# A change to a kernel

A Trainium2 kernel in raw Bass. Each change is traced through the code before it is run; then its result is given, and at the end why.

## The inputs

From the reference program:

~~~python
D_MODEL = 1024
BATCH = 1
SEQ = 256
DEPTH = 2
N_MIXERS = 2
PLE_DIM = 256
FFN_HIDDEN = ((8 * D_MODEL // 3 + 255) // 256) * 256
DA_HEADS = 8
DA_HEAD_DIM = D_MODEL // (2 * DA_HEADS)
Q_BLOCK = 128
NA_HEADS = 16
NA_HEAD_DIM = D_MODEL // NA_HEADS
GRID_W = 64
NA_KR = 8
NA_KC = 16
NORM_EPS = 1e-6
SUBLN_EPS = 1e-5
DEPTH_2 = 1
N_META = 16
D_MIX = D_MODEL
HEAD_DIM = 64
D_ATTN = D_MIX // 2
N_ATTN_HEADS = D_ATTN // HEAD_DIM
D_CONV = D_MIX - D_ATTN
N_CONV_GROUPS = D_CONV // HEAD_DIM
CONV_WIDTH = 3
D_FF = 4 * D_MODEL
EPS = 1e-5
NEG_INF = -1e30
D_IN_PROJ = 3 * D_ATTN + N_ATTN_HEADS + 3 * D_CONV
_drawn_inputs = setup_inputs
def setup_inputs(seed=0):
    out = dict(first_inputs(seed))
    for name, value in second_inputs(seed + 1).items():
        if name != "x":
            out[name + "_2"] = value
    return out
def setup_inputs(seed=0):
    import zlib
    import numpy as np
    out = dict(_drawn_inputs(seed))
    spreads = {}
    factors = {'norm_ple': 4.416,
     'da_lambda_k1': 8.0,
     'da_lambda_q2': 8.0,
     'out_norm_g_2': 3.834,
     'norm_mlp_g_2': 3.586,
     'final_norm_g_2': 2.697}
    for name, (base, spread) in spreads.items():
        noise = np.random.default_rng([zlib.crc32(name.encode()), seed]).standard_normal(out[name].shape)
        drawn = base * np.exp(spread * noise) if base else spread * noise
        out[name] = __import__('jax').numpy.asarray(drawn.astype(out[name].dtype))
    for name, factor in factors.items():
        out[name] = (out[name] * factor).astype(out[name].dtype)
    return out
~~~

## The kernel

This version passes the check below. Parts that the changes do not touch are left out, as marked.

~~~python
import math
from contextlib import ExitStack
import concourse.bass as bass
from concourse import mybir
ALU = mybir.AluOpType
ACT = mybir.ActivationFunctionType
F32 = mybir.dt.float32
F32R = mybir.dt.float32r
I32 = mybir.dt.int32
AX_X = mybir.AxisListType.X
P = 128
D = 1024
S = 256
TB = S // P
META = 16
T = META + S
KD = D // P
X0 = 64
XP = X0 + S
UNIT = 2048
# ... lines 21 to 26 stand in the diff
EPS_HEAD = 1e-5
EPS_2 = 1e-5
HEAD_SCALE = 0.125
MASKED = -1e30
GRID = 64
KR, KC = 8, 16
NEAR = 384
RUN = 5 * 31 + 64
class Order:
    def __init__(self, sem, keys):
        self.sem = sem
        self.place = {k: n + 1 for n, k in enumerate(keys)}
        assert len(self.place) == len(keys)
    def nth(self, *key):
        return self.place[key]
def two_blocks_kernel(nc, t, out):
    ctx = ExitStack()
    with ctx:
        def sb(name, shape, dt=F32):
            return ctx.enter_context(nc.sbuf_tensor(name, shape, dt))
        def sem(name):
            return ctx.enter_context(nc.semaphore(name))
        units = []
# ... lines 50 to 62 left out
        PARTS = [("q", 0), ("k", 0), ("v", 0), ("k", 1), ("v", 1), ("q", 2), ("k", 2), ("v", 2), ("q", 3), ("k", 3), ("v", 3)]
        first = {}
# ... lines 65 to 98 left out
        for kh in range(2):
# ... lines 100 to 113 left out
        wh = sb("wh", [P, RING, UNIT], F32R)
        wl = sb("wl", [P, RING, UNIT], F32R)
        h = sb("h", [P, TB, D])
        hn = sb("hn", [P, TB, D])
        xh = sb("xh", [P, KD, XP], F32R)
        xl = sb("xl", [P, KD, XP], F32R)
# ... lines 120 to 130 left out
        ident = sb("ident", [P, P])
        ones = sb("ones", [P, P])
        stat = sb("stat", [P, 48])
        rstd = sb("rstd", [P, 24])
# ... lines 135 to 139 left out
        r_cols = sb("r_cols", [P, T])
# ... lines 141 to 146 left out
        lam = sb("lam", [P, 4])
        gain_rows = sb("gain_rows", [KD, P])
        gain_cols = sb("gain_cols", [P, KD])
# ... lines 150 to 158 left out
        bank = [ctx.enter_context(nc.psum_tensor(f"bank{i}", [P, 512], F32)) for i in range(8)]
# ... lines 160 to 163 left out
        near = b_reg[:, :].rearrange("p (h m) -> p h m", h=16)
# ... lines 165 to 168 left out
        lams = pt[:, 0, 0:256].rearrange("p (v d) -> p v d", v=4)
        lam_out = pt[:, 0, 256:320]
        sub_col = sb("sub_col", [P, 1])
        dist_i = b_reg[:, 8 * NEAR:9 * NEAR].bitcast(I32)
        dist_f = b_reg[:, 9 * NEAR:10 * NEAR]
        dist_n = b_reg[:, 10 * NEAR:11 * NEAR]
        meta_gain = v_reg[0:META, 0:D]
# ... lines 176 to 195 left out
        diag = pt[:, 1, 0:S]
        head_g = p_in[:, :]
        wf_h = ah[:, :].rearrange("p (k m) -> p k m", k=KD)
        wf_l = al[:, :].rearrange("p (k m) -> p k m", k=KD)
        meta_s = k_reg[0:META, 0:D]
        meta_n = k_reg[0:META, D:2 * D]
        def tok(b):
            return slice(X0 + b * P, X0 + (b + 1) * P)
        NORMS = ["mix0", "ffn0", "ple0", "mix1", "ffn1", "ple1", "fin1", "mix2", "ffn2", "fin2"]
        BC = [(b, c) for b in range(2) for c in range(2)]
# ... lines 206 to 212 stand in the diff
                TURNS += [(f"ple{l}", *k) for k in CB]
        SQ, NRM = [], []
        for n in NORMS:
# ... lines 216 to 218 left out
            elif n != "mix2":
                SQ += [(n, *k) for k in (BC if n == "mix0" else CB)]
                NRM += [(n, *k) for k in (CB if n in LATER + ["fin2"] else BC)] if n != "mix0" else []
            if n == "mix0":
                SQ.append(("meta", 0, 0))
                NRM.append(("meta", 0, 0))
        ATT = [(l, i) for l in range(3) for i in range(16)]
        ITS = [(l, j, b) for l in range(3) for j in range(ffn_shape[l][0]) for b in range(2)]
        s_raw = [sem(f"raw_landed{i}") for i in range(RAW)]
        s_hi = sem("unit_hi")
        s_lo = sem("unit_lo")
        s_used = sem("unit_used")
        sumsq = Order(sem("sumsq"), SQ)
# ... lines 232 to 241 stand in the diff
        q_ready = Order(sem("q_ready"), [(l, c) for l in range(2) for c in (0, 2, 3)])
        q_scaled = Order(sem("q_scaled"), [(1, 0), (1, 2), (1, 3), (2, 0), (2, 1)])
        diag_ready = Order(sem("diag_ready"), [("mix0",), ("mix1",), ("mix2",)])
        r_spread = Order(sem("r_spread"), [("mix0",), ("mix1",), ("mix2",)])
        r_ready = Order(sem("r_ready"), [("mix0",), ("mix1",), ("mix2",)])
# ... lines 247 to 282 left out
        a_hi = Order(sem("a_hi"), ITS)
        a_lo = Order(sem("a_lo"), ITS)
        s_dve = sem("dve_own")
# ... lines 286 to 294 stand in the diff
        s_meta = sem("meta_landed")
        s_small = sem("small_landed")
        s_lamv = sem("lambda_landed")
        s_emb = sem("emb_landed")
        s_bv = sem("bias_v_landed")
        s_rpb = sem("rpb_landed")
        s_late = sem("late_landed")
# ... lines 302 to 307 stand in the diff
        s_fdone = sem("f_product_done")
        s_fabs = sem("f_abs_ready")
        s_fe = sem("f_exp_ready")
# ... lines 311 to 332 left out
        s_store = sem("stored")
        def used(eng, u):
            eng.wait_ge(s_used, u + 1)
# ... lines 336 to 348 stand in the diff
        def up_bank(j, b):
            return bank[2 * b] if j == 0 else bank[4 + b]
        def pp_bank(b, n):
# ... lines 352 to 373 left out
        def _(sp):
            def load_x(c):
                cols = slice(512 * c, 512 * c + 512)
                for b in range(TB):
                    sp.dma_start(h[:, b, cols], t["x"][0].rearrange("(b p) n -> p b n", p=P)[:, b, cols]).then_inc(s_x[c], 16)
            load_x(0)
            for i in range(NU):
                if i >= RAW:
# ... lines 382 to 390 stand in the diff
                for c0, c1, src in units[i]:
                    sp.dma_start(dst[:, :, c0:c1], src).then_inc(s_raw[i % RAW], 16)
            for c in range(2):
                for b in range(TB):
                    sp.wait_ge(s_final[b], c + 1)
                    cols = slice(512 * c, 512 * c + 512)
                    sp.dma_start(out[0].rearrange("(b p) n -> p b n", p=P)[:, b, cols], hn[:, b, cols]).then_inc(s_store, 16)
            sp.wait_ge(s_store, 16 * 2 * TB)
# ... lines 399 to 405 stand in the diff
            own = [0]
            def link(ins):
                own[0] += 1
                ins.then_inc(s_pool, 1)
                pool.wait_ge(s_pool, own[0])
# ... lines 411 to 413 left out
            def load_gain(n):
                if n >= 3:
                    wait(pool, normed, NORMS[n - 2], 1, 1)
                pool.dma_start(gains[:, n % 2, :], gain_of[n].partition_broadcast(P)).then_inc(s_gain[n % 2], 16)
            link(nc.gpsimd.memset(ident[:, :], 0.0))
            nc.gpsimd.affine_select(out=ident[:, :], in_=ident[:, :], compare_op=ALU.not_equal, fill=1.0, base=0,
                                    pattern=[[-1, P]], channel_multiplier=1).then_inc(s_ident, 1)
            nc.gpsimd.iota(dist_i, pattern=[[-1, NEAR]], base=P, channel_multiplier=1).then_inc(s_dist, 1)
            pool.dma_start(meta_s, t["meta_tokens_2"]).then_inc(s_meta, 16)
            pool.dma_start(meta_gain, t["norm_mix_g_2"][0].partition_broadcast(META)).then_inc(s_meta, 16)
# ... lines 424 to 430 stand in the diff
            with nc.allow_non_contiguous_dma("biases and convolution weights, a few KB"):
                pool.dma_start(sub_col[:, :], t["da_subln"][0].rearrange("(p o) -> p o", o=1)).then_inc(s_small, 16)
                pool.dma_start(bias_q[:, :], t["na_b_qkv"][0, 0:2 * D].rearrange("(g p) -> p g", p=P)).then_inc(s_small, 16)
# ... lines 434 to 437 left out
                for at in (0, 64):
                    pool.dma_start(bf[at:at + 8, :], t["b_f_2"].rearrange("a h -> h a")).then_inc(s_small, 16)
# ... lines 440 to 455 left out
            for r in range(2):
                for c in range(GRID):
                    src = bass.AP(tensor=rpb.tensor, offset=(5 - r) * 31 + KC - 1 - c, ap=[[15 * 31, 16], [1, RUN]])
                    row = GRID * r + c
                    pool.dma_start(runs[row:row + 1, :].rearrange("p (h x) -> p h x", h=16),
                                   src.unsqueeze(0)).then_inc(s_rpb, 16)
# ... lines 462 to 465 left out
            for n, hd in enumerate([*range(8, 16), *range(8)]):
# ... lines 467 to 470 left out
                nc.gpsimd.tensor_tensor(near[:, hd, :].rearrange("p (j c) -> p j c", c=GRID), windows,
                                        grid_mask[:, :].unsqueeze(1).to_broadcast([P, 6, GRID]),
                                        ALU.add).then_inc(s_near, 1)
            pool.wait_ge(s_near, 16)
            load_gain(4)
            wait(pool, turned, "mix1", 1, 1)
# ... lines 477 to 503 left out
            wait(pool, r_ready, "mix2")
# ... lines 505 to 519 left out
        def _(act):
            own = [0]
            split = [0]
            def link(ins):
                own[0] += 1
                ins.then_inc(s_act, 1)
                act.wait_ge(s_act, own[0])
            def split_to(n):
                while split[0] < min(n, NU):
                    i = split[0]
                    act.wait_ge(s_raw[i % RAW], landed[i])
                    if i >= RING:
                        used(act, i - RING)
                    nc.scalar.activation(wh[:, i % RING, :], raw[:, i % RAW, :], ACT.Copy).then_inc(s_hi, 1)
                    split[0] += 1
            def square(name, b, c, junk, src=h):
                i = 4 * NORMS.index(name) + 2 * b + c
                nc.scalar.activation(junk, src[:, b, 512 * c:512 * c + 512], ACT.Square, scale=D ** -0.5,
                                     accum_out=stat[:, i:i + 1]).then_inc(sumsq.sem, 1)
            def squares_and_turns(stage, name, c):
                for b in range(TB):
                    i = 2 * c + b
                    wait(act, added, stage, c, b)
                    square(name, b, c, prob[:, i, :] if i < 3 else pt[:, 0, :])
                    turn_hi(name, b, c)
            def turn_hi(name, b, c):
                wait(act, turned, name, b, c)
                if name == "att0":
                    act.wait_ge(s_small, 16 * 9)
                nc.scalar.activation(xh[:, 4 * c:4 * c + 4, tok(b)],
                                     turn_bank(name, b, c)[:, :].rearrange("p (k s) -> p k s", k=4),
                                     ACT.Copy, scale=sub_col[:, 0:1] if name == "att0" else 1.0).then_inc(turned_hi.sem, 1)
# ... lines 552 to 600 stand in the diff
                g, b = s // 2, s % 2
                wait(act, shifted, l, s)
                if l < 2:
                    for m in range(2):
                        ins = nc.scalar.activation(prob[:, s % 3, 256 * m:256 * m + 256], prob[:, s % 3, 256 * m:256 * m + 256],
                                                   ACT.Exp, scale=-1.0, bias=row_neg[:, s % 3, m:m + 1],
                                                   accum_out=row_sum[:, b, 2 * g + m:2 * g + m + 1])
                    ins.then_inc(exped.sem, 1)
                else:
                    n = META + P * (b + 1)
                    nc.scalar.activation(prob_2(s, n), prob_2(s, n), ACT.Exp, scale=-1.0,
                                         bias=row_neg[:, s % 4, 0:1],
                                         accum_out=row_sum[:, b, g:g + 1]).then_inc(exped.sem, 1)
            def copy_turned(l, i):
# ... lines 615 to 620 left out
                nc.scalar.activation(pt[:, i % 2, 0:n], bank[6][:, 0:n], ACT.Copy).then_inc(p_copied.sem, 1)
            def attention_step(l, s):
# ... lines 623 to 629 left out
                if l == 0 and 0 <= e < 16 and e % 4 == 3:
                    g = e // 4
                    wait(act, valued, 0, e)
                    nc.scalar.activation(hn[:, :, 256 * g:256 * g + 256],
                                         bank[7][:, :].rearrange("p (b n) -> p b n", b=TB), ACT.Copy).then_inc(o_out0.sem, 1)
# ... lines 635 to 639 left out
                    for b in range(TB):
                        for m in range(2):
                            at, col = P * (2 * b + m), 4 * b + 2 * (g % 2) + m
# ... lines 643 to 651 stand in the diff
                for j in range(n_it):
                    u = first["up", l, j]
                    if j == 0:
# ... lines 655 to 657 left out
                    for b in range(TB):
# ... lines 659 to 664 left out
                        if l < 2:
                            ins = nc.scalar.activation(e_s[:, b, 0:256], up_bank(j, b)[:, 0:256], ACT.Tanh,
                                                       scale=r_half[:, LATER.index(name), b:b + 1])
# ... lines 668 to 671 left out
                    for b in range(TB):
                        wait(act, a_turned, l, j, b)
                        nc.scalar.activation(ah[:, 0:256 * kt].rearrange("p (k s) -> p k s", s=S)[:, :, b * P:(b + 1) * P],
                                             bank[6 + b][:, 0:kt * P].rearrange("p (k s) -> p k s", s=P),
                                             ACT.Copy).then_inc(a_hi.sem, 1)
                split_to(first["down", l, n_it - 1] + dn + 3)
            for l in range(LAYERS):
# ... lines 679 to 686 left out
                def head_norms(c, b):
                    wait(act, head_root, c)
                    for m in range(4):
                        dst = hn[:, b, 512 * c + P * m:512 * c + P * (m + 1)]
                        at = 8 * c + 4 * b + m
                        ins = nc.scalar.activation(dst, dst, ACT.Copy, scale=hst[:, at:at + 1])
                    ins.then_inc(heads0.sem, 1)
                def v_copy(c):
                    used(act, first["v", 0, c])
                    cols = slice(256 * c, 256 * c + 256)
                    for b in range(TB):
                        ins = nc.scalar.activation(v_s[:, b, cols], part_bank("v", c)[:, S * b:S * b + S], ACT.Copy,
                                                   scale=rstd[:, b:b + 1])
# ... lines 700 to 706 stand in the diff
                nc.scalar.activation(ah[:, 512:1024], bank[6][:, :], ACT.Copy).then_inc(emb_hi.sem, 1)
                if l == 0:
                    wait(act, turned, "meta", 0, 0)
                    nc.scalar.activation(xh[:, :, X0 - META:X0], bank[7][:, 0:P].rearrange("p (k s) -> p k s", k=KD),
                                         ACT.Copy).then_inc(turned_hi.sem, 1)
# ... lines 712 to 747 left out
                wait(act, sumsq, f"ffn{l}", 1, 1)
# ... lines 749 to 753 left out
                for n in range(2):
# ... lines 755 to 759 left out
                    for b in range(TB):
# ... lines 761 to 764 left out
                        else:
                            used(act, u + 1)
                            wait(act, sumsq, name, 1, 1)
                        if n == 1:
                            wait(act, added, f"gt{l}", 0, b)
                        nc.scalar.activation(prob[:, b, :], bank[2 * b + 1 if n == 0 else 4 + b][:, :], ACT.Tanh,
                                             scale=r_half[:, LATER.index(name), b:b + 1]).then_inc(gate_e.sem, 1)
# ... lines 772 to 776 left out
                    if l == 1:
                        for b in range(TB):
                            wait(act, normed, "fin1", b, n)
                            at = 2 * T + 512 * (2 * n + b)
# ... lines 781 to 807 left out
            nc.scalar.activation(f_e, f_e, ACT.Exp, scale=-1.0).then_inc(s_fe, 1)
# ... lines 809 to 811 left out
            nc.scalar.activation(kx[64:72, 0:8:2, :], f_c[64:72, :].unsqueeze(1).to_broadcast([8, 4, T]),
                                 ACT.Copy).then_inc(s_kcum, 1)
# ... lines 814 to 828 left out
            for i in range(2):
                act.wait_ge(s_ynormed, i + 1)
                nc.scalar.activation(xh[:, 4 + 2 * i:6 + 2 * i, X0:XP], y_s[:, 2 * i:2 * i + 2, :],
                                     ACT.Copy).then_inc(turned_hi.sem, 1)
# ... lines 833 to 839 left out
            for c in range(2):
                cols = slice(512 * c, 512 * c + 512)
                wait(act, normed, "fin2", 1, c)
                nc.scalar.activation(hn[:, 1, cols], hn[:, 1, cols], ACT.Copy,
                                     scale=rstd[:, 19:20]).then_inc(s_final[1], 1)
        @block.tensor
        def _(pe):
            def unit(u):
                pe.wait_ge(s_lo, split_count(u))
                return wh[:, u % RING, :], wl[:, u % RING, :]
# ... lines 850 to 854 left out
            def x_of(k, cols):
                return xh[:, k, cols], xl[:, k, cols]
# ... lines 857 to 867 stand in the diff
                wait(pe, normed, name, b, c)
                turn(name, b, c)
# ... lines 870 to 872 left out
            def tokens_unit(u, kh, banks, name, first_kh, last_kh, cols=(tok(0), tok(1)), signal=None, fine=False):
                w_hi, w_lo = (w.rearrange("p (k n) -> p k n", k=4) for w in unit(u))
# ... lines 875 to 887 left out
            def features_unit(u, kh, dst, shared, cols, name, fine=False, free=None, signal=None):
                w_hi, w_lo = (w.rearrange("p (k n) -> p k n", k=4) for w in unit(u))
                for b in range(TB):
                    need(name, b, kh)
                for m in range(4):
# ... lines 893 to 901 left out
                    elif signal and kh == 1:
                        ins.then_inc(signal, 1)
                    if fine or m % 2 == 1:
                        yield
            def first_unit(steps, name, spots):
# ... lines 907 to 925 stand in the diff
                    pass
            def spread_root(name, dst):
                wait(pe, diag_ready, name)
                pe.wait_ge(s_ident, 3)
                nc.tensor.matmul(dst[:, 0:S], ones[:, :], diag, start=True, stop=True).then_inc(r_spread.sem, 1)
            def pair(first_bank):
                return lambda m: bank[first_bank + m // 2][:, 256 * (m % 2):256 * (m % 2) + 256]
# ... lines 933 to 956 left out
            def apply(l, s):
# ... lines 958 to 977 left out
                if 0 <= i < 16:
# ... lines 979 to 991 left out
                    elif l == 1:
                        for m in range(2):
                            hd = 2 * g + m
# ... lines 995 to 1008 left out
            def feed_forward(l):
# ... lines 1010 to 1027 left out
                for j in range(1, n_it + 1):
# ... lines 1029 to 1037 left out
                    for d in range(dn):
                        w_hi, w_lo = (w.rearrange("p (k n) -> p k n", k=2) for w in unit(first["down", l, j - 1] + d))
# ... lines 1040 to 1056 left out
            def meta_turn():
                wait(pe, normed, "meta", 0, 0)
                for k in range(KD):
                    ins = nc.tensor.transpose(bank[7][:, META * k:META * k + META], meta_n[:, k * P:(k + 1) * P],
                                              ident[0:META, 0:META])
                ins.then_inc(turned.sem, 1)
            pe.wait_ge(s_ident, 1)
            for l in range(LAYERS):
                mix = f"mix{l}"
# ... lines 1066 to 1082 stand in the diff
                    dst = part_bank(part, c)
                    at = PARTS.index((part, c))
# ... lines 1085 to 1096 stand in the diff
                            else:
                                ins = three(dst[:, half], (w_hi[:, k, i * P:(i + 1) * P], w_lo[:, k, i * P:(i + 1) * P]),
                                            x_of(k, x_cols), i == 0 and k == 0, k == KD - 1)
                        if i == 1:
                            ins.then_inc(s_used, 1)
                        yield
                u = first["q", l, 0]
                if l == 0:
                    first_pair(x_cols)
# ... lines 1106 to 1113 stand in the diff
                for b in range(TB):
                    for k in range(2):
                        ins = nc.tensor.transpose(bank[6][:, S * k + b * P:S * k + (b + 1) * P],
                                                  p_s[:, b, k * P:(k + 1) * P], ident[:, :])
# ... lines 1118 to 1148 left out
                run(tokens_unit(first["wo", l] + 2, 1, (bank[0], bank[2]), f"att{l}", 0, 1, signal=summed.sem))
                last = tokens_unit(first["wo", l] + 3, 1, (bank[1], bank[3]), f"att{l}", 0, 1, signal=summed.sem)
# ... lines 1151 to 1155 left out
                w_hi, w_lo = (w.rearrange("p (k n) -> p k n", k=2) for w in unit(first["pp", l]))
# ... lines 1157 to 1255 left out
        def _(dve):
            own = [0]
            split = [0]
            def link(ins):
                own[0] += 1
                ins.then_inc(s_dve, 1)
                dve.wait_ge(s_dve, own[0])
            def split_to(n):
                while split[0] < min(n, NU):
                    i = split[0]
                    dve.wait_ge(s_hi, split_count(i))
                    nc.vector.tensor_tensor(wl[:, i % RING, :], raw[:, i % RAW, :],
                                            wh[:, i % RING, :].bitcast(F32), ALU.subtract).then_inc(s_lo, 1)
                    split[0] += 1
            def inv_root(y, x, signal=None):
                rows, n = x.shape
                m, t_ = root_m[0:rows, 0:n], root_t[0:rows, 0:n]
                nc.vector.tensor_scalar(m, x, -0.5, None, ALU.mult)
                link(nc.vector.tensor_scalar(y.bitcast(I32), x.bitcast(I32), -0.5, float(0x5F3759DF), ALU.mult, ALU.add))
                for step in range(3):
                    if n == 1:
                        link(nc.vector.scalar_tensor_tensor(out=t_, in0=y, scalar=m, in1=y, op0=ALU.mult, op1=ALU.mult))
                    else:
                        link(nc.vector.tensor_tensor(t_, y, y, ALU.mult))
                        link(nc.vector.tensor_tensor(t_, t_, m, ALU.mult))
                    ins = nc.vector.scalar_tensor_tensor(out=y, in0=t_, scalar=1.5, in1=y, op0=ALU.add, op1=ALU.mult)
                    if signal and step == 2:
                        ins.then_inc(signal, 1)
                    else:
                        link(ins)
            def gain_there(i):
                dve.wait_ge(s_gain[i % 2], 16 * ((i + 1) // 2))
            def row_roots(name, eps, signal=None):
                i = NORMS.index(name)
                wait(dve, sumsq, name, 1, 1)
                parts = stat[:, 4 * i:4 * i + 4].rearrange("p (b c) -> p b c", b=TB)
                link(nc.vector.scalar_tensor_tensor(out=root_x[:, 0:2], in0=parts[:, :, 0], scalar=eps, in1=parts[:, :, 1],
                                                    op0=ALU.add, op1=ALU.add))
                r_ = rstd[:, 2 * i:2 * i + 2]
                inv_root(r_, root_x[:, 0:2], signal)
                return r_
# ... lines 1297 to 1309 left out
            def diagonal(name, r_):
                for b in range(TB):
                    ins = nc.vector.tensor_scalar(diag[:, b * P:(b + 1) * P], ident[:, :], r_[:, b:b + 1], None, ALU.mult)
                ins.then_inc(diag_ready.sem, 1)
# ... lines 1314 to 1400 left out
            def head_sums(g):
                wait(dve, head_sq, 2, g)
                for b in range(TB):
                    at = 8 * b + 4 * g
# ... lines 1405 to 1430 left out
            def feed_forward(l):
# ... lines 1432 to 1434 left out
                for j in range(n_it):
# ... lines 1436 to 1453 left out
                    for b in range(TB):
                        wait(dve, a_hi, l, j, b)
                        v = (slice(None), slice(None), slice(b * P, (b + 1) * P))
                        nc.vector.tensor_tensor(al[:, 0:256 * kt].rearrange("p (k s) -> p k s", s=S)[v],
                                                bank[6 + b][:, 0:kt * P].rearrange("p (k s) -> p k s", s=P),
                                                ah[:, 0:256 * kt].bitcast(F32).rearrange("p (k s) -> p k s", s=S)[v],
                                                ALU.subtract).then_inc(a_lo.sem, 1)
                u = first["down", l, n_it - 1] + dn
                split_to(u + 3)
                def done(n, b):
                    if (n, b) == (1, 1):
                        used(dve, u - 1)
# ... lines 1466 to 1528 stand in the diff
                                                   r_cols[:, META:T].unsqueeze(1).to_broadcast([P, 2, S]), ALU.mult)
                def q_over_rms(c):
                    used(dve, first["q", l, c] + (1 if c == 0 else 0))
                    wait(dve, r_ready, f"mix{l}")
                    for i in range(2 if c == 0 else 1):
                        src = bank[i] if c == 0 else part_bank("q", c)
                        g = 2 * c + 2 * i
                        if l == 1:
                            ins = over_rms(q_t, g, src)
                        else:
                            ins = nc.vector.scalar_tensor_tensor(out=q_t[:, g:g + 2, :],
                                                                 in0=src[:, :].rearrange("p (g s) -> p g s", g=2),
                                                                 scalar=HEAD_SCALE,
                                                                 in1=r_cols[:, META:T].unsqueeze(1).to_broadcast([P, 2, S]),
                                                                 op0=ALU.mult, op1=ALU.mult)
                    ins.then_inc((q_ready if l == 0 else q_scaled).sem, 1)
                def k_out(c):
                    used(dve, first["k", l, c])
                    ins = over_rms(k_t, 2 * c, part_bank("k", c))
                    if l == 1:
                        link(ins)
                        for m in range(2 * c, 2 * c + 2):
                            ins = nc.vector.tensor_scalar(k_t[:, m, :], k_t[:, m, :], bias_q[:, 8 + m:9 + m], None, ALU.add)
                    ins.then_inc(k_ready.sem, 1)
                def v_out(c):
# ... lines 1554 to 1557 left out
                    src = part_bank("v", c)[:, :].rearrange("p (b n) -> p b n", b=TB)
                    dve.wait_ge(s_bv, 16)
                    for b in range(TB):
                        at = 2 * NORMS.index("mix1") + b
                        ins = nc.vector.scalar_tensor_tensor(out=v_s[:, b, cols], in0=src[:, b, :], scalar=rstd[:, at:at + 1],
# ... lines 1563 to 1572 stand in the diff
                if l == 0:
# ... lines 1574 to 1580 stand in the diff
                    for s in steps:
                        attention_step(l, s)
# ... lines 1583 to 1585 left out
                    if slot % 2 == 1:
                        {"q": q_over_rms, "k": k_out, "v": v_out}[part](c)
# ... lines 1588 to 1607 left out
                for n in range(2):
# ... lines 1609 to 1613 left out
                    for b in range(TB):
# ... lines 1615 to 1620 left out
                        nc.vector.tensor_tensor(h[:, b, 512 * n:512 * n + 512], h[:, b, 512 * n:512 * n + 512],
                                                prob[:, b, :], ALU.add).then_inc(added.sem, 1)
# ... lines 1623 to 1625 left out
                        else:
                            scale_half("fin1", b, n, dst=w1)
                            wait(dve, normed, "fin1", b, n)
# ... lines 1629 to 1635 left out
                else:
                    wait(dve, sumsq, "mix2", 1, 1)
# ... lines 1638 to 1755 left out
LAM_INIT = 0.8 - 0.6 * math.exp(-0.3 * 0)
LATER = ["ffn0", "ple0", "mix1", "ffn1", "ple1", "ffn2"]
# ... lines 1758 to 1772 left out
~~~

## The check

Each version is built for the chip and then run in the instruction-level simulator with its race detector on. The run must end, and the outputs must be finite and agree with the reference within bounds. A version can fail by a data race, a semaphore race, a deadlock, NaN or inf, wrong values, a read of memory that it has not written, or a refusal by the build. The simulator fills memory that was never written with NaN and refuses most reads of bytes that still belong to an earlier tile.

## Change 1, to the kernel above

~~~diff
--- before.py
+++ after.py
@@ -21,6 +21,7 @@
 RAW = 4
 RING = 4
 LAYERS = 2
+PIECED = 4
 FFN = 2816
 FF2 = 4096
 EPS = 1e-6
@@ -206,7 +207,7 @@
         CB = [(b, c) for c in range(2) for b in range(2)]
         TURNS = []
         for l in range(3):
-            TURNS += [(f"mix{l}", *k) for k in CB] + ([("meta", 0, 0)] if l == 0 else [])
+            TURNS += [(f"mix{l}", *k) for k in CB] if l else [("meta", 0, 0)]
             TURNS += [(f"att{l}", b, c) for c in range(2) for b in range(2)]
             TURNS += [(f"ffn{l}", *k) for k in CB]
             if l < 2:
@@ -232,10 +233,11 @@
         normed = Order(sem("normed"), NRM)
         rooted = Order(sem("rooted"), [(n,) for n in LATER if n != "mix1"])
         turned = Order(sem("turned"), [k for k in TURNS if (k[0], k[2]) != ("att2", 1)])
-        HALVED = [k for k in TURNS if (k[0], k[2]) != ("mix0", 0)]
+        HALVED = TURNS
         turned_hi = Order(sem("turned_hi"), HALVED)
         turned_lo = Order(sem("turned_lo"), HALVED)
-        FIRST = [(k, 0) for k in range(4)] + [(k, 1) for k in range(4)]
+        FIRST = [(c, k) for c in range(2) for k in range(4)]
+        first_turned = Order(sem("first_blocks_turned"), FIRST)
         first_hi = Order(sem("first_blocks_hi"), FIRST)
         first_lo = Order(sem("first_blocks_lo"), FIRST)
         QUARTERS = [(l, c) for l in range(2) for c in range(4)]
@@ -286,9 +288,9 @@
         s_act = sem("act_own")
         s_pool = sem("pool_own")
         s_pe = sem("pe_own")
-        s_x = [sem(f"x_landed{b}") for b in range(TB)]
+        s_x = [sem(f"x_columns_landed{c}") for c in range(2)]
         s_gain = [sem(f"gain_landed{i}") for i in range(2)]
-        s_first = [sem(f"first_unit_landed{k}") for k in range(8)]
+        s_piece = [[sem(f"unit{u}_piece{k}_landed") for k in range(4)] for u in range(PIECED)]
         s_gain_first = sem("gain_first_landed")
         s_gturned = sem("gain_first_turned")
         s_gcols = sem("gain_cols_ready")
@@ -302,6 +304,8 @@
         s_ident = sem("ident_ready")
         s_dist = sem("dist_ready")
         s_near = sem("near_ready")
+        s_abs = sem("distances_ready")
+        s_slopes = sem("slopes_ready")
         s_lamr = sem("lambda_ready")
         s_consts2 = sem("consts2_ready")
         s_wf = sem("wf_ready")
@@ -336,13 +340,10 @@
         def wait(eng, order, *key):
             eng.wait_ge(order.sem, order.nth(*key))
         def split_count(u):
-            return 4 * (u + 1) if u < 2 else u + 7
-        def first_bank(b, k):
-            at = 6 if b == 0 else (7, 2, 3, 3)[k]
-            return bank[at][:, k * P:(k + 1) * P]
+            return 4 * (u + 1) if u < PIECED else u + 1 + 3 * PIECED
+        def first_bank(c, k):
+            return bank[((6, 7, 2, 3), (4, 5, 6, 7))[c][k]][:, 0:S]
         def turn_bank(name, b, c):
-            if (name, c) == ("mix0", 1):
-                return bank[4 + b]
             if name in ("att0", "att1") and c == 0:
                 return bank[b]
             return bank[6 + b]
@@ -382,9 +383,10 @@
                     sp.wait_ge(s_lo, split_count(i - RAW))
                 dst = raw[:, i % RAW, :]
                 dst = dst.rearrange("p (k n) -> p k n", n=units[i][-1][1])
-                if i < 2:
+                if i < PIECED:
+                    n = dst.shape[1] // 4
                     for k in range(4):
-                        sp.dma_start(dst[:, k, :], units[i][0][2][:, k, :]).then_inc(s_first[4 * i + k], 16)
+                        sp.dma_start(dst[:, n * k:n * k + n, :], units[i][0][2][:, n * k:n * k + n, :]).then_inc(s_piece[i][k], 16)
                         if (i, k) == (0, 1):
                             load_x(1)
                     continue
@@ -399,7 +401,7 @@
         landed = []
         count = [0] * RAW
         for i in range(NU):
-            count[i % RAW] += 16 * len(units[i]) if i >= 2 else 0
+            count[i % RAW] += 16 * len(units[i]) if i >= PIECED else 0
             landed.append(count[i % RAW])
         @block.gpsimd
         def _(pool):
@@ -424,7 +426,7 @@
             nc.gpsimd.memset(r_cols[:, 0:META], 1.0).then_inc(s_ident, 1)
             pool.wait_ge(s_ident, 2)
             nc.gpsimd.memset(ones[:, :], 1.0).then_inc(s_ident, 1)
-            pool.wait_ge(s_first[7], 16)
+            pool.wait_ge(s_piece[1][3], 16)
             for v, name in enumerate(("da_lambda_q1", "da_lambda_k1", "da_lambda_q2", "da_lambda_k2")):
                 pool.dma_start(lams[:, v, :], t[name][0].partition_broadcast(P)).then_inc(s_lamv, 16)
             pool.dma_start(p_s, t["p"][0, 0].rearrange("(b p) n -> p b n", p=P)).then_inc(s_emb, 16)
@@ -552,49 +554,45 @@
             def turns_hi(name, c):
                 for b in range(TB):
                     turn_hi(name, b, c)
-            def gained_hi(b, c, k):
-                return nc.scalar.activation(xh[:, 4 * c + k, tok(b)], first_bank(b, k) if c == 0 else
-                                            turn_bank("mix0", b, c)[:, k * P:(k + 1) * P], ACT.Copy,
-                                            scale=gain_cols[:, 4 * c + k:4 * c + k + 1])
-            def first_turn_hi(b, c):
-                wait(act, turned, "mix0", b, c)
-                for k in range(4):
-                    ins = gained_hi(b, c, k)
-                ins.then_inc(turned_hi.sem, 1)
+            def gained_hi(c, k):
+                wait(act, first_turned, c, k)
+                nc.scalar.activation(xh[:, 4 * c + k, X0:XP], first_bank(c, k), ACT.Copy,
+                                     scale=gain_cols[:, 4 * c + k:4 * c + k + 1]).then_inc(first_hi.sem, 1)
             def split_block(u, k):
+                act.wait_ge(s_piece[u][k], 16)
                 nc.scalar.activation(wh[:, u, 512 * k:512 * k + 512], raw[:, u, 512 * k:512 * k + 512],
                                      ACT.Copy).then_inc(s_hi, 1)
             act.dma_start(gain_rows[:, :], t["norm_mix"][0].rearrange("(k p) -> k p", p=P)).then_inc(s_gain_first, 16)
             act.wait_ge(s_gturned, 1)
             nc.scalar.activation(gain_cols[:, :], bank[3][:, 0:KD], ACT.Copy).then_inc(s_gcols, 1)
             act.wait_ge(s_gcols, 1)
-            wait(act, turned, "mix0", 0, 0)
             for k in range(4):
-                gained_hi(0, 0, k).then_inc(first_hi.sem, 1)
-            wait(act, turned, "mix0", 1, 0)
+                gained_hi(0, k)
             for k in range(4):
-                gained_hi(1, 0, k).then_inc(first_hi.sem, 1)
-                if k == 2:
-                    continue
-                for at in (2, 3) if k == 3 else (k,):
-                    act.wait_ge(s_first[at], 16)
-                    split_block(0, at)
-            for b in range(TB):
-                first_turn_hi(b, 1)
+                split_block(0, k)
             for k in range(4):
-                act.wait_ge(s_first[4 + k], 16)
+                gained_hi(1, k)
                 split_block(1, k)
-            split[0] = 2
-            split_to(3)
-            for b in range(TB):
-                for c in range(2):
-                    square("mix0", b, c, hn[:, b, 512 * c:512 * c + 512])
+            for k in range(4):
+                split_block(2, k)
+                square("mix0", k // 2, k % 2, hn[:, k // 2, 512 * (k % 2):512 * (k % 2) + 512])
+            for k in range(4):
+                split_block(3, k)
+            split[0] = PIECED
             act.wait_ge(s_meta, 32)
             nc.scalar.activation(meta_n, meta_s, ACT.Square, scale=D ** -0.5,
                                  accum_out=stat[0:META, 40:41]).then_inc(sumsq.sem, 1)
-            split_to(4)
+            def spread_root(name, src):
+                wait(act, r_spread, name)
+                nc.scalar.activation(r_cols[:, META:T], src[:, 0:S], ACT.Copy).then_inc(r_ready.sem, 1)
+            spread_root("mix0", bank[4])
+            split_to(5)
             act.wait_ge(s_lamr, 1)
             nc.scalar.activation(lam[:, 2:4], lam[:, 0:2], ACT.Exp).then_inc(s_lamr, 1)
+            act.wait_ge(s_abs, 1)
+            for hd in range(8):
+                ins = nc.scalar.activation(near[:, hd, :], dist_f, ACT.Copy, scale=-(2.0 ** -(hd + 1)))
+            ins.then_inc(s_slopes, 1)
             def exponentials(l, s):
                 if s >= 16:
                     return
@@ -643,9 +641,6 @@
                             ins = nc.scalar.activation(p_in[:, at:at + P], hn[:, b, P * (2 * g + m):P * (2 * g + m + 1)],
                                                        ACT.Square, accum_out=hst_m[:, 8 * (g // 2) + col:8 * (g // 2) + col + 1])
                     ins.then_inc(head_sq.sem, 1)
-            def spread_root(name, src):
-                wait(act, r_spread, name)
-                nc.scalar.activation(r_cols[:, META:T], src[:, 0:S], ACT.Copy).then_inc(r_ready.sem, 1)
             def feed_forward(l):
                 n_it, kt, dn = ffn_shape[l]
                 name = f"ffn{l}"
@@ -700,7 +695,8 @@
                     ins.then_inc(v_ready.sem, 1)
                 u = first["q", l, 0]
                 split_to(u + 2 + 3)
-                spread_root(f"mix{l}", bank[4])
+                if l == 1:
+                    spread_root("mix1", bank[4])
                 q_out(0)
                 split_to(first["k", l, 0] + 4)
                 wait(act, emb_turned, l)
@@ -857,11 +853,11 @@
             def need(name, b, c):
                 wait(pe, turned_lo, name, b, c)
             def turn(name, b, c):
-                if c == 1 and name != "mix0" and not name.startswith("att"):
+                if c == 1 and not name.startswith("att"):
                     need(name, b, 0)
                 for k in range(4):
                     ins = nc.tensor.transpose(turn_bank(name, b, c)[:, k * P:(k + 1) * P],
-                                              (h if name == "mix0" else hn)[:, b, (4 * c + k) * P:(4 * c + k + 1) * P],
+                                              hn[:, b, (4 * c + k) * P:(4 * c + k + 1) * P],
                                               ident[:, :])
                 ins.then_inc(turned.sem, 1)
             def norm_turn(name, b, c):
@@ -907,19 +903,24 @@
                 for at, _ in enumerate(steps):
                     if at in spots:
                         norm_turn(name, spots.index(at), 1)
+            def first_turns(c):
+                pe.wait_ge(s_x[c], 32)
+                for k in range(4):
+                    for b in range(TB):
+                        ins = nc.tensor.transpose(first_bank(c, k)[:, b * P:(b + 1) * P],
+                                                  h[:, b, (4 * c + k) * P:(4 * c + k + 1) * P], ident[:, :])
+                    ins.then_inc(first_turned.sem, 1)
             def first_pair(cols):
                 for kh in range(2):
                     w_hi, w_lo = (w[:, kh, :].rearrange("p (k n) -> p k n", k=4) for w in (wh, wl))
                     for k in range(4):
-                        for b in range(TB):
-                            if kh == 0:
-                                wait(pe, first_lo, k, b)
-                            elif k == 0:
-                                need("mix0", b, 1)
+                        wait(pe, first_lo, kh, k)
                         pe.wait_ge(s_lo, 4 * kh + k + 1)
                         for m in range(4):
                             ins = three(pair(0)(m), (w_hi[:, k, m * P:(m + 1) * P], w_lo[:, k, m * P:(m + 1) * P]),
                                         x_of(4 * kh + k, cols), kh == 0 and k == 0 and m % 2 == 0, kh == 1 and k == 3)
+                        if (kh, k) == (0, 1):
+                            first_turns(1)
                     ins.then_inc(s_used, 1)
             def run(steps):
                 for _ in steps:
@@ -1066,17 +1067,8 @@
                 if l == 0:
                     pe.wait_ge(s_gain_first, 16)
                     nc.tensor.transpose(bank[3][:, 0:KD], gain_rows[:, :], ident[0:KD, 0:KD]).then_inc(s_gturned, 1)
-                    for b in range(TB):
-                        if b == 0:
-                            pe.wait_ge(s_x[0], 32)
-                        if b == 1:
-                            pe.wait_ge(s_gcols, 1)
-                        for k in range(4):
-                            ins = nc.tensor.transpose(first_bank(b, k), h[:, b, k * P:(k + 1) * P], ident[:, :])
-                        ins.then_inc(turned.sem, 1)
-                    pe.wait_ge(s_x[1], 32)
-                    for b in range(TB):
-                        turn(mix, b, 1)
+                    first_turns(0)
+                    pe.wait_ge(s_gcols, 1)
                 x_cols = slice(X0, XP)
                 def quarter(part, c):
                     u = first[part, l, c]
@@ -1085,12 +1077,15 @@
                     if at >= 3:
                         before, bc = PARTS[max(at - 4, 0)]
                         wait(pe, {"q": q_ready, "k": k_ready, "v": v_ready}[before], l, bc)
-                    w_hi, w_lo = (w.rearrange("p (k n) -> p k n", k=KD) for w in unit(u))
+                    hi_lo = (wh[:, u % RING, :], wl[:, u % RING, :]) if u < PIECED else unit(u)
+                    w_hi, w_lo = (w.rearrange("p (k n) -> p k n", k=KD) for w in hi_lo)
                     for i in range(2):
                         half = slice(S * i, S * i + S)
                         for k in range(KD):
+                            if u < PIECED and i == 0 and k % 2 == 0:
+                                pe.wait_ge(s_lo, 4 * u + k // 2 + 1)
                             if part == "v":
-                                if (l, k // 4) != (0, 0):
+                                if l > 0:
                                     need(mix, i, k // 4)
                                 ins = three(dst[:, half], x_of(k, tok(i)), (w_hi[:, k, :], w_lo[:, k, :]),
                                             i == 0 and k == 0, k == KD - 1)
@@ -1106,8 +1101,12 @@
                 else:
                     first_unit(features_unit(u, 0, pair(0), True, x_cols, mix, fine=True), mix, (1, 2))
                     run(features_unit(u + 1, 1, pair(0), True, x_cols, mix))
-                spread_root(mix, bank[4])
-                run(quarter("k", 0))
+                if l == 0:
+                    run(quarter("k", 0))
+                    spread_root(mix, bank[4])
+                else:
+                    spread_root(mix, bank[4])
+                    run(quarter("k", 0))
                 if l == 0:
                     meta_turn()
                 pe.wait_ge(s_emb, 16 * (l + 1))
@@ -1466,63 +1465,49 @@
                     else:
                         wait(dve, summed, f"dn{l}", n, b)
                 add_scale(f"dn{l}", f"ple{l}" if l < 2 else "fin2", done)
-            def gained_lo(b, c, k):
+            def gained_lo(c, k):
+                wait(dve, first_hi, c, k)
                 at = 4 * c + k
-                return nc.vector.scalar_tensor_tensor(out=xl[:, at, tok(b)],
-                                                      in0=first_bank(b, k) if c == 0 else
-                                                      turn_bank("mix0", b, c)[:, k * P:(k + 1) * P],
-                                                      scalar=gain_cols[:, at:at + 1], in1=xh[:, at, tok(b)].bitcast(F32),
-                                                      op0=ALU.mult, op1=ALU.subtract)
-            def first_turn_lo(b, c):
-                wait(dve, turned_hi, "mix0", b, c)
-                for k in range(4):
-                    ins = gained_lo(b, c, k)
-                ins.then_inc(turned_lo.sem, 1)
+                nc.vector.scalar_tensor_tensor(out=xl[:, at, X0:XP], in0=first_bank(c, k), scalar=gain_cols[:, at:at + 1],
+                                               in1=xh[:, at, X0:XP].bitcast(F32), op0=ALU.mult,
+                                               op1=ALU.subtract).then_inc(first_lo.sem, 1)
             def split_block(u, k):
                 at = slice(512 * k, 512 * k + 512)
                 dve.wait_ge(s_hi, 4 * u + k + 1)
                 nc.vector.tensor_tensor(wl[:, u, at], raw[:, u, at], wh[:, u, at].bitcast(F32),
                                         ALU.subtract).then_inc(s_lo, 1)
             dve.wait_ge(s_gcols, 1)
-            wait(dve, first_hi, 3, 0)
+            for c in range(2):
+                for k in range(4):
+                    gained_lo(c, k)
+                    split_block(c, k)
             for k in range(4):
-                gained_lo(0, 0, k).then_inc(first_lo.sem, 1)
+                split_block(2, k)
+            diagonal("mix0", row_roots("mix0", EPS))
             for k in range(4):
-                wait(dve, first_hi, k if k < 2 else 3, 1)
-                gained_lo(1, 0, k).then_inc(first_lo.sem, 1)
-                split_block(0, k)
-            for b in range(TB):
-                first_turn_lo(b, 1)
-            for k in range(4):
-                split_block(1, k)
-            split[0] = 2
-            split_to(3)
-            diagonal("mix0", row_roots("mix0", EPS))
-            wait(dve, sumsq, "meta", 0, 0)
-            dve.wait_ge(s_meta, 32)
-            link(nc.vector.tensor_scalar(stat[0:META, 40:41], stat[0:META, 40:41], EPS_2, None, ALU.add))
-            inv_root(rstd[0:META, 20:21], stat[0:META, 40:41])
-            nc.vector.scalar_tensor_tensor(out=meta_n, in0=meta_s, scalar=rstd[0:META, 20:21], in1=meta_gain,
-                                           op0=ALU.mult, op1=ALU.mult).then_inc(normed.sem, 1)
-            split_to(4)
-            dve.wait_ge(s_lamv, 64)
-            for m in range(2):
-                ins = nc.vector.tensor_tensor_reduce(out=lam_out, in0=lams[:, 2 * m, :], in1=lams[:, 2 * m + 1, :],
-                                                     scale=1.0, scalar=0.0, op0=ALU.mult, op1=ALU.add,
-                                                     accum_out=lam[:, m:m + 1])
-                if m == 0:
-                    link(ins)
-            ins.then_inc(s_lamr, 1)
-            dve.wait_ge(s_dist, 1)
-            link(nc.vector.tensor_copy(dist_f, dist_i))
-            link(nc.vector.tensor_scalar(dist_n, dist_f, -1.0, None, ALU.mult))
-            link(nc.vector.tensor_tensor(dist_f, dist_f, dist_n, ALU.max))
-            for hd in range(8):
-                ins = nc.vector.tensor_scalar(near[:, hd, :], dist_f, -(2.0 ** -(hd + 1)), None, ALU.mult)
-            link(ins)
-            dve.wait_ge(s_lamr, 2)
-            nc.vector.tensor_scalar(lam[:, 0:1], lam[:, 2:3], lam[:, 3:4], LAM_INIT, ALU.subtract, ALU.add).then_inc(s_lamr, 1)
-            dve.wait_ge(s_lamr, 3)
+                split_block(3, k)
+            split[0] = PIECED
+            def distances():
+                dve.wait_ge(s_dist, 1)
+                link(nc.vector.tensor_copy(dist_f, dist_i))
+                link(nc.vector.tensor_scalar(dist_n, dist_f, -1.0, None, ALU.mult))
+                nc.vector.tensor_tensor(dist_f, dist_f, dist_n, ALU.max).then_inc(s_abs, 1)
+            def lambda_sums():
+                dve.wait_ge(s_lamv, 64)
+                for m in range(2):
+                    ins = nc.vector.tensor_tensor_reduce(out=lam_out, in0=lams[:, 2 * m, :], in1=lams[:, 2 * m + 1, :],
+                                                         scale=1.0, scalar=0.0, op0=ALU.mult, op1=ALU.add,
+                                                         accum_out=lam[:, m:m + 1])
+                    if m == 0:
+                        link(ins)
+                ins.then_inc(s_lamr, 1)
+            def meta_norm():
+                wait(dve, sumsq, "meta", 0, 0)
+                dve.wait_ge(s_meta, 32)
+                link(nc.vector.tensor_scalar(stat[0:META, 40:41], stat[0:META, 40:41], EPS_2, None, ALU.add))
+                inv_root(rstd[0:META, 20:21], stat[0:META, 40:41])
+                nc.vector.scalar_tensor_tensor(out=meta_n, in0=meta_s, scalar=rstd[0:META, 20:21], in1=meta_gain,
+                                               op0=ALU.mult, op1=ALU.mult).then_inc(normed.sem, 1)
             for l in range(LAYERS):
                 def over_rms(dst, g, src):
                     return nc.vector.tensor_tensor(dst[:, g:g + 2, :], src[:, :].rearrange("p (g s) -> p g s", g=2),
@@ -1563,10 +1548,19 @@
                                                              in1=bias_v[:, cols], op0=ALU.mult, op1=ALU.add)
                     ins.then_inc(v_ready.sem, 1)
                 u = first["q", l, 0]
-                split_to(u + 2 + 3)
-                q_over_rms(0)
-                split_to(first["k", l, 0] + 4)
-                k_out(0)
+                if l == 0:
+                    distances()
+                    lambda_sums()
+                    q_over_rms(0)
+                    meta_norm()
+                    wait(dve, normed, "meta", 0, 0)
+                    k_out(0)
+                    split_to(u + 2 + 3)
+                else:
+                    split_to(u + 2 + 3)
+                    q_over_rms(0)
+                    split_to(first["k", l, 0] + 4)
+                    k_out(0)
                 wait(dve, emb_hi, l)
                 nc.vector.tensor_tensor(al[:, 512:1024], bank[6][:, :], ah[:, 512:1024].bitcast(F32),
                                         ALU.subtract).then_inc(emb_lo.sem, 1)
@@ -1574,7 +1568,14 @@
                     wait(dve, turned_hi, "meta", 0, 0)
                     nc.vector.tensor_tensor(xl[:, :, X0 - META:X0], bank[7][:, 0:P].rearrange("p (k s) -> p k s", k=KD),
                                             xh[:, :, X0 - META:X0].bitcast(F32), ALU.subtract).then_inc(turned_lo.sem, 1)
-                if l == 1:
+                if l == 0:
+                    split_to(first["k", l, 0] + 4)
+                    dve.wait_ge(s_lamr, 2)
+                    nc.vector.tensor_scalar(lam[:, 0:1], lam[:, 2:3], lam[:, 3:4], LAM_INIT, ALU.subtract,
+                                            ALU.add).then_inc(s_lamr, 1)
+                    dve.wait_ge(s_lamr, 3)
+                    dve.wait_ge(s_slopes, 1)
+                else:
                     dve.wait_ge(s_near, 16)
                 for slot, steps in enumerate(STEPS):
                     part, c = part_of_slot(slot)
~~~

### Trace

**Step 1. The diff in order.**
- `PIECED = 4` is new. `TURNS` drops the four mix0 keys and keeps meta, and `HALVED = TURNS`.
- `FIRST` is now keyed (c, k). `first_turned` is new.
- `s_x` is named by columns. `s_first[8]` becomes `s_piece[4][4]`. `s_abs` and `s_slopes` are new.
- `split_count` gets a new formula. `first_bank(c, k)` gives banks 6,7,2,3 for c=0 and 4,5,6,7 for c=1, columns 0:256. The mix0 case leaves `turn_bank`.
- SP loads units 0..3 in four pieces each, and `landed` counts from unit 4. Pool waits on `s_piece[1][3]`.
- ACT gets `gained_hi(c,k)` over 256 tokens, piecewise splits of units 0..3, interleaved squares, an earlier mix0 `spread_root`, `split_to(5)`, and slopes into `near`.
- PE gets `first_turns(c)`, a `first_pair` that issues `first_turns(1)` inside, piece waits in `quarter`, and quarter k before the spread.
- DVE gets `gained_lo`, splits, the diagonal, and the functions `distances`, `lambda_sums` and `meta_norm`, called in layer 0. The lambda finish moves later.

**Step 2. Split counts.** Do the formula and the increments agree? Units 0..3 give four increments each, so s_lo is 4, 8, 12, 16. `u + 1 + 3 * PIECED` gives 17 at u=4 and 18 at u=5, which continues by one. SP for unit 4 waits `split_count(0)` = 4, so all of raw slot 0 has been read. For unit 7 it waits 16. `split[0] = PIECED` on both engines makes unit 4 the next, and its ACT split waits `used(act, 0)` before overwriting wh slot 0. The counts agree.

**Step 3. Piece shapes.** Units 0 and 1 are [P,4,512], so n=1 and piece k is elements 512k..512k+511. Units 2 and 3, read by `quarter` with k=KD, are [P,8,256], so n=2 and piece k has the same range. `split_block` waits `s_piece[u][k]` at 16, one DMA per semaphore. The loader takes only `units[i][0]`; whether units 2 and 3 have a single part stands in left-out lines. In `quarter`, k%2==0 waits 4u+k//2+1: for u=2, k=0 that is 9, and for k=6 it is 12. Piece k//2 covers blocks k and k+1, so each matmul of half 0 has its data, and half 1 follows.

**Step 4. Start of PE, bank by bank.** The order is:
- `nc.tensor.transpose(bank[3][:, 0:KD], gain_rows[:, :], ...)`, then_inc s_gturned.
- `first_turns(0)`: `pe.wait_ge(s_x[0], 32)`, then eight transposes into `first_bank(0, k)`: k=0 bank 6, k=1 bank 7, k=2 bank 2, k=3 bank 3, columns 0:128 and 128:256.
- `pe.wait_ge(s_gcols, 1)`.

ACT does `act.wait_ge(s_gturned, 1)`, then reads `bank[3][:, 0:KD]` into gain_cols and increments s_gcols. Is that read ordered before PE's k=3, b=0 transpose, which writes bank[3][:, 0:128] over the same columns 0..7? The only PE wait between the gain transpose and that write is s_x[0]. Its increments come from SP's `load_x(0)`, issued first with no wait on ACT. s_gcols is waited only after all eight transposes. The old code had `if b == 1: pe.wait_ge(s_gcols, 1)` before the token block that used bank 3. That block is removed, and the replacement wait stands behind the bank 3 write.

**Step 5. Any indirect order for step 4?** s_gain_first and s_ident precede the gain transpose. ACT's first `wait(act, first_turned, 0, 0)` runs the other way, from PE to ACT. No edge goes from ACT's gain_cols copy to PE. If x has landed when the gain transpose is issued, PE runs through banks 6, 7, 2 and reaches bank 3 while ACT may still be reading. The skill's PSUM page says a TensorE write and a ScalarE read on one bank and quadrant at the same time raise a collision, and that engines must be guarded by bank. Late arrival of x would hide it in time but orders nothing. This is an unordered write after read, present in the program on every schedule.

**Step 6. `first_turns(1)`.** It writes banks 4,5,6,7 after the matmuls of (kh,k)=(0,1). PE has by then waited first_lo for (0,0) and (0,1), and `gained_lo` reads banks 6 and 7 after first_hi, so both readers of those banks have finished. Banks 4 and 5 have no earlier use in the printed lines. Banks 2 and 3 are not touched here.

**Step 7. Later reuse of these banks.** `first_pair` waits first_lo through (1,3), so every reader of all eight blocks is finished before quarter k, the spread into bank 4, `meta_turn` into bank 7, or the embedding turn into bank 6. x_of in the v quarter needs no `need` in layer 0, since the same waits on PE cover xh and xl.

**Step 8. Deadlock around mix0.** ACT runs gained c=0, split 0, gained c=1 with split 1, split 2 with squares, split 3, the meta square, then waits r_spread. DVE runs gained_lo and split 0, then c=1 and split 1, then split 2, `row_roots` and diagonal, and needs only those ACT outputs. PE's `first_turns(1)` needs first_lo(0,1) and s_lo 2. DVE reaches these after ACT's gained_hi(0,1) and split_block(0,1), none of which needs c=1. Quarter k needs s_lo 12, and the spread needs the diagonal. After the spread, ACT does split_to(5), with s_used 1 from `first_pair`, then waits s_lamr 1 and s_abs. DVE gives both before q_over_rms. meta_norm needs only sumsq and s_meta. No cycle shows.

**Step 9. Orders and data.** The squares run k//2, k%2 = (0,0),(0,1),(1,0),(1,1), matching BC. ACT's reads of h columns 512.. follow first_turned for c=1, after PE's s_x[1] wait. turned's first key is meta, as PE increments it. ACT writes near heads 0..7 from dist_f behind s_abs, and DVE waits s_slopes before the attention steps. lam is read behind s_lamr 2 and 3. The slopes are a ScalarE copy with a negative immediate scale, legal in SBUF. Left-out users of mix0 keys cannot be seen.

**Step 10. Weighing.** One fault stands: ACT's read of bank 3 columns 0:8 for gain_cols and PE's transpose for (c,k)=(0,3) into the same columns have no semaphore between them. Everything else printed closes. It comes in the first instructions, so a race report is forecast ahead of any value comparison; corrupted gains would be its consequence.

Verdict before the run: it fails with a data race (chance of passing: 6 in 100).

### Result

The version failed with a data race.

~~~text
PsumBankConflict: PSUM bank conflict (core 0): PE WRITE(bank3) and the earlier Activation READ(bank3) both use PSUM bank 3, partitions 0-31, and nothing orders them: the earlier instruction is Activation instruction #2 and engine PE is only synchronized with Activation instructions through #0.
Prior Instruction I-705 : ACT Activation wait:S[gain_first_turned]>=1 out=[dt.float32@gain_cols_set:[[8, 128], [1, 8]]] in=[dt.float32@bank3_set:[[512, 128], [1, 8]], 0, 1, 0] func=ActivationFunctionType.Copy  update:S[gain_cols_ready]++1
Current Instruction I-2070 :  PE Matmult out=[dt.float32@bank3_set:[[512, 128], [1, 128]]] in=[dt.float32@ident_set:[[128, 128], [1, 128]], dt.float32@h_set+384:[[2048, 128], [1, 128]]] start_tensor_calc=True stop_tensor_calc=True is_transpose=True tile_size=(128, 128) tile_position=(0, 0) 
~~~

## Trying a fix

Step 4 found this fault. I-705 is the `gain_cols` copy reading 8 columns of `bank3`; I-2070 is the transpose at `h_set+384`, block (0, 3). PE knows Activation only "through #0", and the copy is #2. A repair can put the `s_gcols` wait before that write.

~~~diff
--- before.py
+++ after.py
@@ -1068,6 +1068,6 @@
                     pe.wait_ge(s_gain_first, 16)
                     nc.tensor.transpose(bank[3][:, 0:KD], gain_rows[:, :], ident[0:KD, 0:KD]).then_inc(s_gturned, 1)
+                    pe.wait_ge(s_gcols, 1)
                     first_turns(0)
-                    pe.wait_ge(s_gcols, 1)
                 x_cols = slice(X0, XP)
                 def quarter(part, c):
~~~

The copy increments `s_gcols`, so every transpose of `first_turns(0)` now follows the read of bank 3. The copy needs only `s_gturned`, which PE signals before the wait, so no cycle arises and no count changes. The reuse of banks 4 to 7 is covered by `first_lo`. What remains is a second fault behind this early one, likely in left-out users of `near` or of the moved lambda work. Chance of passing: 77 in 100.

The patched version passed the check.

The run confirms that no race or wrong value is left under the checker; the patched version was not run on a chip. The patch cures the fault but adds more order than needed. The six transposes into banks 6, 7 and 2 now wait for the gain copy too, so that overlap is given up. A wait inside `first_turns`, just ahead of c=0, k=3, would do. The forecast's likely second fault in left-out lines did not show.

## Why change 1 failed

The deciding rule is the PSUM page's: engines must be kept apart by bank and quadrant. Before the change, `if b == 1: pe.wait_ge(s_gcols, 1)` came ahead of the b=1 blocks, which alone used bank 3.

On a chip (not run) the order depends on when x lands. The PSUM page says such an overlap raises `PSUM_COLLISION` and mostly gives the reader wrong data. A read that came later still would take turned x values as gains.

The trace in hindsight. The forecast before the run was right. Step 4 decided it, and step 5 rightly found no indirect edge. Step 3's question whether units 2 and 3 have one part rests on left-out lines, as does step 9's on other users of mix0 keys.

To carry over. When a change moves work to other PSUM banks or reorders it, list for each bank and quadrant the last access by each other engine. Check that each is ordered, directly or through other semaphores, before the first new access there; a wait placed after the group of writes comes too late.
